# A change to a kernel

A Trainium2 kernel in Tile. Each change is traced through the code before it is run; then its result is given, and at the end why.

## The inputs

From the reference program:

~~~python
D_MODEL = 1024
BATCH = 1
SEQ = 1024
DEPTH = 1
GRID_W = 64
CTX_LEN = 256
N_MIXERS = 2
N_A_LAYERS = (DEPTH + N_MIXERS - 1) // N_MIXERS
N_B_LAYERS = DEPTH // N_MIXERS
POOL_WINDOWS = (2, 4, 8, 16)
POOL_GROUPS = 4
POOL_GROUP_DIM = D_MODEL // POOL_GROUPS
NA_HEADS = 16
NA_HEAD_DIM = D_MODEL // NA_HEADS
WIN_H = 8
WIN_W = 16
COL_BAND = 2 * WIN_W
D_FF = 2816
CONV_W = 3
ADA_CHUNKS = 6
EPS = 1e-6
NEG_INF = -1e30
kernel_name = 'hybrid_pool_natten_dit_block'
_drawn_inputs = setup_inputs
def setup_inputs(seed: int = 0) -> dict:
    key = jax.random.key(seed)
    ks = jax.random.split(key, 19)
    D = D_MODEL
    G = POOL_GROUP_DIM
    def nrm(k, shape, s):
        return jax.random.normal(k, shape, jnp.float32) * s
    return {
        'x': nrm(ks[0], (BATCH, SEQ, D), 1.0),
        'c': nrm(ks[1], (BATCH, D), 1.0),
        'ctx': nrm(ks[2], (BATCH, CTX_LEN, D), 1.0),
        'c_ctx': nrm(ks[3], (D,), 1.0),
        'ada_w': nrm(ks[4], (DEPTH, D, ADA_CHUNKS * D), 0.5 * D ** -0.5),
        'ada_b': nrm(ks[5], (DEPTH, ADA_CHUNKS * D), 0.02),
        'mix_pre_g': 1.0 + nrm(ks[6], (DEPTH, D), 0.05),
        'mix_post_g': 1.0 + nrm(ks[7], (DEPTH, D), 0.05),
        'ffn_pre_g': 1.0 + nrm(ks[8], (DEPTH, D), 0.05),
        'ffn_post_g': 1.0 + nrm(ks[9], (DEPTH, D), 0.05),
        'pool_w': nrm(ks[10], (N_A_LAYERS, POOL_GROUPS, G, G), G ** -0.5),
        'pool_scale': 1.0 + nrm(ks[11], (N_A_LAYERS, D), 0.1),
        'na_w_qkv': nrm(ks[12], (N_B_LAYERS, D, 3 * D), D ** -0.5),
        'na_w_o': nrm(ks[13], (N_B_LAYERS, D, D), D ** -0.5),
        'na_rpb': nrm(ks[14], (N_B_LAYERS, NA_HEADS, 2 * WIN_H - 1, 2 * WIN_W - 1), 0.5),
        'ffn_w_up': nrm(ks[15], (DEPTH, D, 2 * D_FF), D ** -0.5),
        'ffn_conv_w': nrm(ks[16], (DEPTH, CONV_W, 2 * D_FF), CONV_W ** -0.5),
        'ffn_conv_b': nrm(ks[17], (DEPTH, 2 * D_FF), 0.02),
        'ffn_w_down': nrm(ks[18], (DEPTH, D_FF, D), D_FF ** -0.5),
    }
def setup_inputs(seed=0):
    import zlib
    import numpy as np
    out = dict(_drawn_inputs(seed))
    spreads = {}
    factors = {'mix_pre_g': 3.61,
     'mix_post_g': 3.759,
     'ffn_pre_g': 3.001,
     'ffn_post_g': 3.77,
     'ffn_conv_b': 7.456}
    for name, (base, spread) in spreads.items():
        noise = np.random.default_rng([zlib.crc32(name.encode()), seed]).standard_normal(out[name].shape)
        drawn = base * np.exp(spread * noise) if base else spread * noise
        out[name] = __import__('jax').numpy.asarray(drawn.astype(out[name].dtype))
    for name, factor in factors.items():
        out[name] = (out[name] * factor).astype(out[name].dtype)
    return out
~~~

## The kernel

This version passes the check below. Lines that stand in the diff are not repeated here, as marked.

~~~python
from contextlib import ExitStack
import concourse.bass as bass
import concourse.tile as tile
from concourse import mybir
from concourse.masks import make_identity
# ... lines 6 to 11 stand in the diff
PSUM = bass.MemoryType.PSUM
DRAM = bass.MemoryType.DRAM
# ... lines 14 to 298 stand in the diff
    tin = np.arange(P)[:, None]
    for g, w in enumerate((2, 4, 8, 16)):
        to = np.arange(BW)[None] - ED
        band[:, g] = ((tin >= to - w // 2) & (tin < to + w // 2)) * np.float32(1.0 / w)
        band[:, g] -= (tin == to)
        for e, t in ((0, np.arange(ED)[None]), (1, np.arange(T - ED, T)[None])):
            ti = tin + (0 if e == 0 else T - P)
            lo, hi = np.maximum(t - w // 2, 0), np.minimum(t + w // 2, T)
            edge[:, e, g] = ((ti >= lo) & (ti < hi)) * (1.0 / (hi - lo)).astype(np.float32)
            edge[:, e, g] -= (ti == t)
    return band.reshape(P, G * BW), edge
def kernel(**inputs):
    import numpy as np
    import concourse.bacc as bacc
    from concourse.bass_utils import run_bass_kernel_spmd
    i = {k: np.asarray(v) for k, v in inputs.items()}
    def col(v):
        return v.reshape(-1, P).T
    band, edge = _bands(np)
# ... lines 318 to 327 stand in the diff
        "gains_r": np.concatenate([i["pool_scale"][:1], i["mix_post_g"], i["ffn_post_g"]], 0),
        "pool_w": pw,
        "band": band,
        "band_e": edge,
        "w_up": i["ffn_w_up"][0].reshape(NK, P, 2 * NF, P).transpose(2, 1, 0, 3),
        "conv": conv.reshape(4, 2 * NF, P).transpose(2, 1, 0),
        "w_down": i["ffn_w_down"][0].reshape(NF, P, D),
    }
    arrays = {f"in_{k}": np.ascontiguousarray(v) for k, v in arrays.items()}
    nc = bacc.Bacc("TRN2", target_bir_lowering=False, num_devices=1)
    args = [nc.dram_tensor(k, v.shape, mybir.dt.from_np(v.dtype), kind="ExternalInput").ap()
            for k, v in arrays.items()]
    args.append(nc.dram_tensor("out_x", (T, D), F32, kind="ExternalOutput").ap())
    with tile.TileContext(nc) as tc:
        pool_ffn_block(tc, *args)
    r = run_bass_kernel_spmd(nc, [arrays], core_ids=[0])
    return r.results[0]["out_x"].reshape(1, T, D)
~~~

## The check

Each version is built for the chip and then run in the instruction-level simulator with its race detector on. The run must end, and the outputs must be finite and agree with the reference within bounds. A version can fail by a data race, a semaphore race, a deadlock, NaN or inf, wrong values, a read of memory that it has not written, or a refusal by the build. The simulator fills memory that was never written with NaN and refuses most reads of bytes that still belong to an earlier tile. Tile gives a tile its slot at its first write; tiles of one tag take their slots in the order in which the code first writes them, while other ready work may be reordered; a deadlock over slots is found when the kernel is built. The race detector takes semaphore waits and drains, with what follows from them, as order. Queue order serves between TensorE's matmuls and transposes, except in the row-tile case below; on another engine it does not order a compute instruction's write after an earlier compute instruction's read, whatever the distance. It also counts as data races, when nothing orders them, two engines on one PSUM bank and 32-partition quadrant, reads included; two matmuls from different row tiles of one tiling mode into one bank and quadrant; and two Pool instructions in which different Q7 cores both read or both write the same 16 partitions, the cores being counted from each operand's start partition. A wait on an engine's compute instruction covers its earlier compute instructions. Most reads of SBUF or PSUM bytes last written under another tensor's name are refused, padding included.

## Change 1, to the kernel above

~~~diff
--- before.py
+++ after.py
@@ -6,6 +6,7 @@
 from concourse._compat import with_exitstack
 F32 = mybir.dt.float32
 F32R = mybir.dt.float32r
+BF16 = mybir.dt.bfloat16
 AF = mybir.ActivationFunctionType
 ALU = mybir.AluOpType
 AX = mybir.AxisListType
@@ -14,285 +15,639 @@
 P = 128
 D = 1024
 T = 1024
+H = 512
 NK = D // P
 NT = T // P
 FF = 2816
 NF = FF // P
+NH = NF // 2
 G = 4
 BW = 144
 ED = 8
 EPS = 1e-6
-GROUPS = ((0, 1, 2), (3, 4, 5), (6, 7))
+NPAGE = 44
+NRAW = 6
+NPLAIN = 2
 @with_exitstack
-def pool_ffn_block(ctx, tc, x, c_cols, ada, ada_bc, ada_br, gains_c, gains_r, pool_w,
+def pool_ffn_block(ctx, tc, x, c_cols, ada, ada2, ada_bc, ada_br, gains_c, gains_r, pool_w,
                    band, band_e, w_up, conv, w_down, out):
     nc = tc.nc
     V, A, PL, PE = nc.vector, nc.scalar, nc.gpsimd, nc.tensor
     const = ctx.enter_context(tc.tile_pool(name="const", bufs=1))
     small = ctx.enter_context(tc.tile_pool(name="small", bufs=4))
-    pages = ctx.enter_context(tc.tile_pool(name="pages", bufs=49))
+    pages = ctx.enter_context(tc.tile_pool(name="pages", bufs=1))
     psum = ctx.enter_context(tc.tile_pool(name="psum", bufs=4, space=PSUM))
     dram = ctx.enter_context(tc.tile_pool(name="dram", bufs=1, space=DRAM))
+    ctx.enter_context(tc.manual_schedule())
     def page(name, dt=F32):
-        return pages.tile([P, 1024], dt, name=name, tag="page")
+        return pages.tile([P, 1024], dt, name=name, tag="page", bufs=NPAGE)
+    def rawt(name):
+        return pages.tile([P, 1024], F32, name=name, tag="raw", bufs=NRAW)
     def pst(name):
         return psum.tile([P, 1024], F32, name=name, tag="ps")
-    def load(ap, name):
-        t = page(name)
+    def load(ap, name, mk=page):
+        t = mk(name)
         nc.sync.dma_start(out=t, in_=ap)
         return t
-    def split(src, hi_eng, name):
-        hi = page(name + "_hi", F32R)
-        lo = page(name + "_lo", F32R)
-        if hi_eng is A:
-            A.copy(hi, src)
-        else:
-            hi_eng.tensor_copy(hi, src)
-        V.tensor_tensor(lo, src, hi.bitcast(F32), ALU.subtract)
-        return hi, lo
     def cst(name, shape):
         return const.tile(shape, F32, name=name, tag=name)
-    cc = cst("cc", [P, NK])
+    def sub(o, a, b):
+        V.tensor_tensor(o, a, b, ALU.subtract)
+    def split2(src, name):
+        hi, lo = page(name + "_hi", F32R), page(name + "_lo", F32R)
+        A.copy(hi, src)
+        sub(lo, src, hi.bitcast(F32))
+        return hi, lo
+    def split1(src, name, eng=None):
+        t = page(name + "_hl", F32R)
+        if eng is V:
+            V.tensor_copy(t[:, 0:H], src)
+        else:
+            A.copy(t[:, 0:H], src)
+        sub(t[:, H:2 * H], src, t[:, 0:H].bitcast(F32))
+        return t[:, 0:H], t[:, H:2 * H]
+    def half(hl, i):
+        return tuple(t[:, i * H:(i + 1) * H] for t in hl)
+    todo = []
+    def at(t):
+        return lambda fn: todo.append((t, len(todo), fn))
+    def run_todo():
+        for _, _, fn in sorted(todo, key=lambda e: e[:2]):
+            fn()
+        todo.clear()
+    cc, abc, gc = cst("cc", [P, NK]), cst("abc", [P, 4, NK]), cst("gc", [P, 2, NK])
+    bnde, cv = cst("bnde", [P, 2, G, ED]), cst("cv", [P, 2 * NF, 4])
+    ident, ones = cst("ident", [P, P]), cst("ones", [P, P])
+    eps, mhalf = cst("eps", [P, 1]), cst("mhalf", [P, 1])
+    sc, th = cst("sc", [P, NK]), cst("th", [P, NK])
+    z, zs = cst("z", [P, 2, G, ED]), cst("zs", [P, 2, NK, ED])
+    sc1, sh1 = cst("sc1", [P, NK]), cst("sh1", [P, NK])
+    a2, sh2 = cst("a2", [P, NK]), cst("sh2", [P, NK])
     nc.sync.dma_start(out=cc, in_=c_cols)
-    bnd = cst("bnd", [P, G * BW])
-    nc.sync.dma_start(out=bnd, in_=band)
-    xt = [load(x[j * P:(j + 1) * P], f"x{j}") for j in range(NT)]
-    bnde = cst("bnde", [P, 2, G, ED])
-    nc.sync.dma_start(out=bnde, in_=band_e)
-    abc = cst("abc", [P, 4, NK])
-    nc.sync.dma_start(out=abc, in_=ada_bc)
-    gc = cst("gc", [P, 2, NK])
-    nc.sync.dma_start(out=gc, in_=gains_c)
-    cv = cst("cv", [P, 2 * NF, 4])
-    ident = cst("ident", [P, P])
+    V.memset(ones, 1.0)
+    V.memset(eps, EPS)
+    V.memset(mhalf, -0.5)
+    def row_load(row, name):
+        t = page(name)
+        V.memset(t, 0.0)
+        nc.sync.dma_start(out=t[0:1, :], in_=row)
+        return t
+    psr0 = row_load(gains_r[0:1], "psr0")
+    g10 = row_load(gains_r[1:2], "g10")
+    acc_g = row_load(ada_br[0:1], "acc_g")
+    for t, a in ((bnde, band_e), (abc, ada_bc), (gc, gains_c)):
+        nc.sync.dma_start(out=t, in_=a)
     make_identity(nc, ident)
-    ones = cst("ones", [P, P])
-    V.memset(ones, 1.0)
-    sc = cst("sc", [P, NK])
-    th = cst("th", [P, NK])
     A.activation(th, cc, AF.Tanh, scale=0.5)
     V.tensor_scalar(th, th, 0.5, 0.5, ALU.mult, ALU.add)
     V.tensor_tensor(sc, th, cc, ALU.mult)
-    eps = cst("eps", [P, 1])
-    V.memset(eps, EPS)
-    mhalf = cst("mhalf", [P, 1])
-    V.memset(mhalf, -0.5)
     def rstd_of(src, name):
-        junk = page("junk")
+        junk = pages.tile([P, 1024], BF16, name="junk", tag="junk", bufs=1)
         ms = small.tile([P, 1], F32, name=name + "m", tag="ms")
         A.activation(junk, src, AF.Square, scale=1.0 / 32.0, accum_out=ms)
         r = small.tile([P, 1], F32, name=name + "r", tag="rs")
         PL.tensor_tensor(r, ms, eps, ALU.add)
         PL.tensor_tensor(r, r, mhalf, ALU.pow)
         return r
-    def matvec(chunk, name, bias_row=None):
-        acc = page(name + "_acc")
-        if bias_row is not None:
-            V.memset(acc, 0.0)
-            nc.sync.dma_start(out=acc[0:1, :], in_=bias_row)
+    def row_bcast(acc, q):
+        for h in range(2):
+            PE.matmul(q[:, h * H:(h + 1) * H], ones, acc[:, h * H:(h + 1) * H], start=True, stop=True)
+    def mac(acc, w, k, first):
+        if first:
+            V.tensor_scalar(acc, w, sc[:, k:k + 1], None, ALU.mult)
+        else:
+            V.scalar_tensor_tensor(acc, w, sc[:, k:k + 1], acc, ALU.mult, ALU.add)
+    def col_sums(acc, n, r, bias, q=None):
+        q = (pst("csum") if q is None else q).rearrange("p (a b) -> p a b", b=P)
+        for k in range(n):
+            PE.transpose(q[:, k, :], acc[:, k * P:(k + 1) * P], ident)
+        V.tensor_reduce(r, q[:, 0:n, :], AX.X, ALU.add)
+        V.tensor_tensor(r, r, bias, ALU.add)
+    st_ = {}
+    def matvec(chunk, acc, times, fresh, lead=7.0):
         for k in range(NK):
-            w = load(ada[chunk, :, k, :], name + "_w")
-            if k == 0 and bias_row is None:
-                V.tensor_scalar(acc, w, sc[:, 0:1], None, ALU.mult)
+            def ld(k=k):
+                st_[chunk, k] = load(ada[chunk, :, k, :], "ada_w", rawt)
+            def go(k=k):
+                if k == 0 and fresh:
+                    st_[acc] = page("acc")
+                mac(st_[acc], st_.pop((chunk, k)), k, k == 0 and fresh)
+            at(times[k] - lead)(ld)
+            at(times[k])(go)
+    U = 1.46
+    st_["g1"] = acc_g
+    tsc = [3 + U * (k + 1) for k in range(NK)]
+    matvec(1, "sc1", tsc, True)
+    def head_rows():
+        q = pst("psq")
+        row_bcast(psr0, q)
+        st_["psr"] = page("psr")
+        A.copy(st_["psr"], q)
+        q = pst("g1q")
+        row_bcast(g10, q)
+        st_["gr"] = page("gr")
+        A.copy(st_["gr"], q)
+        q = pst("zq")
+        PE.matmul(q[:, 0:2 * G * ED], ones, bnde.rearrange("p a g e -> p (a g e)"), start=True, stop=True)
+        A.copy(z.rearrange("p a g e -> p (a g e)"), q[:, 0:2 * G * ED])
+    at(4)(head_rows)
+    pw, wa, xt, bj, dt, de = {}, {}, {}, {}, {}, {}
+    def ld_band():
+        st_["band"] = page("bnd")
+        nc.sync.dma_start(out=st_["band"][:, 0:G * BW], in_=band)
+    at(8.5)(ld_band)
+    for i in range(2):
+        def ld(i=i):
+            pw[i] = load(pool_w[:, i], f"pw{i}")
+        at(9 + i)(ld)
+    def a1_fin():
+        col_sums(st_.pop("sc1"), NK, sc1, abc[:, 1, :])
+        V.scalar_tensor_tensor(sc1, sc1, 1.0, gc[:, 0, :], ALU.add, ALU.mult)
+    at(16)(a1_fin)
+    a1 = sc1
+    def wa_fin(i):
+        v = pw[i].rearrange("p (g k c) -> p g k c", g=2, k=2)
+        s = st_["psr"].rearrange("p (g c) -> p g c", g=G)[:, 2 * i:2 * i + 2, None, :]
+        V.tensor_tensor(v, v, s.to_broadcast([P, 2, 2, 256]), ALU.mult)
+        wa[i] = page("pwa")
+        for gk in range(4):
+            ss = slice(gk * 256, (gk + 1) * 256)
+            V.tensor_scalar(wa[i][:, ss], pw[i][:, ss], a1[:, 4 * i + gk:4 * i + gk + 1], None, ALU.mult)
+    at(18.5)(lambda: wa_fin(0))
+    at(20)(lambda: wa_fin(1))
+    order = ["x0", "x1", "g0", "x2", "g1", "x3", "g2", "x4", "g3", "x5", "g4", "x6", "g5", "x7", "g6", "g7"]
+    arr = {n: 18.5 + U * (p + 1) for p, n in enumerate(order)}
+    matvec(2, "g1", [arr[f"g{k}"] for k in range(NK)], False)
+    PQ = {}
+    for j in range(NT):
+        def ld(j=j):
+            xt[j] = load(x[j * P:(j + 1) * P], f"x{j}")
+        def bands(j=j):
+            r = rstd_of(xt[j], f"rx{j}")
+            b = page(f"band{j}")
+            bnd = st_["band"]
+            PL.tensor_scalar(b[:, 0:G * BW], bnd[:, 0:G * BW], r, 0.0, ALU.mult, ALU.add)
+            bv = b[:, 0:G * BW].rearrange("p (g w) -> p g w", g=G)
+            if j == 0:
+                PL.tensor_scalar(bv[:, :, ED:2 * ED], bnde[:, 0], r, 0.0, ALU.mult, ALU.add)
+            if j == NT - 1:
+                PL.tensor_scalar(bv[:, :, P:P + ED], bnde[:, 1], r, 0.0, ALU.mult, ALU.add)
+            bj[j] = bv
+        at(arr[f"x{j}"] - 7)(ld)
+        at(arr[f"x{j}"])(bands)
+    def pool_mm(q, h, g, cx, j, first, last):
+        ch = (2 * g + cx) * P
+        o = j * P - ED
+        lo, hi = max(o, h * H), min(j * P + P + ED, h * H + H)
+        PE.matmul(q[:, cx * H + lo - h * H:cx * H + hi - h * H], xt[j][:, ch:ch + P], bj[j][:, g, lo - o:hi - o],
+                  start=first, stop=last, skip_group_check=True)
+    def evac(h, g, q):
+        dt[h, g] = page("dt")
+        A.copy(dt[h, g], q)
+    def pool0(j):
+        for g in range(G):
+            if j == 0:
+                PQ[g] = pst("dq")
+            for cx in range(2):
+                pool_mm(PQ[g], 0, g, cx, j, j == 0, j == 4)
+            if j == 4:
+                evac(0, g, PQ[g])
+    for j in range(5):
+        at(arr[f"x{j}"] + 2)(lambda j=j: pool0(j))
+    def pool1(g):
+        q = pst("dq")
+        for cx in range(2):
+            for j in range(3, 8):
+                pool_mm(q, 1, g, cx, j, j == 3, j == 7)
+        evac(1, g, q)
+    for g in range(G):
+        at(arr["x7"] + 2.5 + 2 * g)(lambda g=g: pool1(g))
+    def edge(e):
+        t = page("de").rearrange("p (a b) -> p a b", b=P)
+        e0 = 0 if e == 0 else 384
+        for g in range(G):
+            dv = dt[e, g].rearrange("p (a b) -> p a b", b=H)[:, :, e0:e0 + P]
+            V.tensor_tensor(t[:, 2 * g:2 * g + 2, :], dv,
+                            a1[:, 2 * g:2 * g + 2, None].to_broadcast([P, 2, P]), ALU.mult)
+        te = t[:, :, 0:ED] if e == 0 else t[:, :, P - ED:P]
+        V.tensor_tensor(te, te, zs[:, e], ALU.add)
+        de[e] = t
+    def g1_fin():
+        q = pst("g1s")
+        row_bcast(st_.pop("g1"), q)
+        V.tensor_tensor(st_["gr"], q, st_["gr"], ALU.mult)
+    at(arr["g7"] + 1.5)(g1_fin)
+    tsh = [arr["g7"] + U * (k + 1) for k in range(NK)]
+    matvec(0, "sh1", tsh, True)
+    def sh1_fin():
+        col_sums(st_.pop("sh1"), NK, sh1, abc[:, 0, :])
+        for e in range(2):
+            V.tensor_tensor(zs[:, e].rearrange("p (g k) e -> p g k e", k=2),
+                            z[:, e, :, None, :].to_broadcast([P, G, 2, ED]),
+                            sh1.rearrange("p (g k) -> p g k", k=2)[:, :, :, None].to_broadcast([P, G, 2, ED]),
+                            ALU.mult)
+            edge(e)
+    at(tsh[7] + 1.5)(sh1_fin)
+    x1d = [dram.tile([P, D], F32, name=f"x1d{j}", tag=f"x1d{j}") for j in range(NT)]
+    ut, yq, xn, rr = {}, {}, {}, {}
+    def ymm(j):
+        h, tl = j // 4, (j % 4) * P
+        q = yq[j] = pst("yq")
+        for g in range(G):
+            for k in range(2):
+                ct = 2 * g + k
+                ws = slice(((g % 2) * 2 + k) * 256, ((g % 2) * 2 + k + 1) * 256)
+                if j in (0, NT - 1):
+                    lt, rt = de[h][:, ct, :], pw[g // 2][:, ws]
+                else:
+                    lt, rt = dt[h, g][:, k * H + tl:k * H + tl + P], wa[g // 2][:, ws]
+                PE.matmul(q[:, g * 256:(g + 1) * 256], lt, rt, start=(k == 0 and g % 2 == 0), stop=(k == 1),
+                          skip_group_check=True)
+        rr[j] = rstd_of(q, f"ry{j}")
+    def resid(j):
+        t = page("ty")
+        V.scalar_tensor_tensor(t, yq.pop(j), rr[j], st_["gr"], ALU.mult, ALU.mult)
+        PL.tensor_tensor(xt[j], xt[j], t, ALU.add)
+    def renorm(j):
+        rr[j] = rstd_of(xt[j], f"rz{j}")
+        xn[j] = page("xn")
+        PL.tensor_scalar(xn[j], xt[j], rr[j], 0.0, ALU.mult, ALU.add)
+        nc.sync.dma_start(out=x1d[j], in_=xt[j])
+    def transp(h):
+        for cp in range(4):
+            tq = pst("tq")
+            for c in range(2):
+                for jj in range(4):
+                    PE.transpose(tq[:, c * H + jj * P:c * H + (jj + 1) * P],
+                                 xn[4 * h + jj][:, (2 * cp + c) * P:(2 * cp + c + 1) * P], ident)
+            ut[cp, h] = page("ut")
+            A.copy(ut[cp, h], tq)
+    ty = {1: 35, 2: 38.5, 3: 46, 4: 51.5, 5: 55, 0: tsh[7] + 5, 6: tsh[7] + 8.5, 7: tsh[7] + 12}
+    ready = arr["g7"] + 4
+    for n, j in enumerate((1, 2, 3, 4, 5, 0, 6, 7)):
+        at(ty[j])(lambda j=j: ymm(j))
+        b = max(ready, ty[j] + 5)
+        ready = b + 2.5
+        at(b)(lambda j=j: resid(j))
+        at(b + 4)(lambda j=j: renorm(j))
+    at(ty[0] + 16)(lambda: transp(0))
+    at(ty[7] + 16)(lambda: transp(1))
+    aop, araw = {}, {}
+    def raw_up(f):
+        araw[f] = load(w_up[f].rearrange("p k f -> p (k f)"), "wup", rawt)
+    def hi2(src, key):
+        t = page("hi", F32R)
+        A.copy(t, src)
+        st_[key] = t
+    def lo2(src, key):
+        hi = st_.pop(key)
+        lo = page("lo", F32R)
+        sub(lo, src, hi.bitcast(F32))
+        return hi, lo
+    plain = {}
+    traw = {0: 65, 1: 66.5, NF: 68, NF + 1: 69.5}
+    for f, t in traw.items():
+        at(t - 7)(lambda f=f: raw_up(f))
+        def go(f=f):
+            hi2(araw[f], "p")
+            plain[f] = lo2(araw.pop(f), "p")
+        at(t + 2)(go)
+    def mod_half(n, hf, times):
+        for kk in range(4):
+            def ld(kk=kk):
+                st_["a2w", n, hf, kk] = load(ada2[n, hf, :, kk], "ada2w", rawt)
+            def go(kk=kk):
+                w = st_.pop(("a2w", n, hf, kk))
+                if kk == 0:
+                    st_["acc2", n, hf] = page("acc2")
+                acc = st_["acc2", n, hf][:, 0:H]
+                for k in range(2):
+                    mac(acc, w[:, k * H:(k + 1) * H], 2 * kk + k, kk + k == 0)
+            at(times[kk] - 7)(ld)
+            at(times[kk])(go)
+        def fin():
+            s = slice(4 * hf, 4 * hf + 4)
+            r = a2 if n == 0 else sh2
+            col_sums(st_.pop(("acc2", n, hf)), 4, r[:, s], abc[:, 3 - n, s],
+                     hq[NF + n][:, H:] if hf else None)
+            if n == 0:
+                V.scalar_tensor_tensor(r[:, s], r[:, s], 1.0, gc[:, 1, s], ALU.add, ALU.mult)
+        at(times[3] + 1)(fin)
+    for hf, t0 in ((0, 70), (1, 85)):
+        mod_half(0, hf, [t0 + U * (k + 1) for k in range(4)])
+        mod_half(1, hf, [t0 + U * (k + 5) for k in range(4)])
+    bop = {}
+    def modulate(cp, h):
+        for c in range(2):
+            k = 2 * cp + c
+            s = slice(c * H, (c + 1) * H)
+            A.activation(ut[cp, h][:, s], ut[cp, h][:, s], AF.Identity, bias=sh2[:, k:k + 1], scale=a2[:, k:k + 1])
+    def b_split(src, name, cp):
+        hi2(src, "b")
+        bop[name, cp] = lo2(src, "b")
+    def bx(name, k):
+        hi, lo = bop[name, k // 2]
+        s = slice((k % 2) * H, (k % 2 + 1) * H)
+        return hi[:, s], lo[:, s]
+    def prod(o, a, b, start, stop, ks=range(4)):
+        for k in ks:
+            (ah, al), (bh, bl) = a, bx(b, k)
+            s = slice(k * P, (k + 1) * P)
+            PE.matmul(o, ah[:, s], bh, start=start and k == 0, stop=False, skip_group_check=True)
+            PE.matmul(o, ah[:, s], bl, start=False, stop=False, skip_group_check=True)
+            PE.matmul(o, al[:, s], bh, start=False, stop=stop and k == 3, skip_group_check=True)
+    def halves(hl, i):
+        return tuple(t[:, i * H:(i + 1) * H] for t in hl)
+    pf = [0, 1, NF, NF + 1]
+    hq = {}
+    def plain_mm(hf, kh, cps):
+        b = ("11", "12")[hf] if kh == 0 else ("21", "22")[hf]
+        for cp in cps:
+            for f in pf:
+                if f not in hq:
+                    hq[f] = pst("hq")
+                prod(hq[f][:, hf * H:(hf + 1) * H], halves(plain[f], kh), b, kh == 0, kh == 1,
+                     (2 * cp, 2 * cp + 1))
+    def half0(kh, cp):
+        c = 2 * kh + cp
+        modulate(c, 0)
+        b_split(ut[c, 0], ("11", "21")[kh], cp)
+        plain_mm(0, kh, (cp,))
+    t0 = {0: 84, 1: 98.5}
+    for kh in range(2):
+        for cp in range(2):
+            at(t0[kh] + 2 * cp)(lambda kh=kh, cp=cp: half0(kh, cp))
+    def half1(kh, cp):
+        c = 2 * kh + cp
+        modulate(c, 1)
+        b_split(ut[c, 1], ("12", "22")[kh], cp)
+    for kh in range(2):
+        for cp in range(2):
+            at(103 + 4 * kh + 2 * cp)(lambda kh=kh, cp=cp: half1(kh, cp))
+    def t_sum(cp):
+        u11, u12, u21, u22 = ut[cp, 0], ut[cp, 1], ut[cp + 2, 0], ut[cp + 2, 1]
+        t3 = page("t3")
+        sub(t3, u22, u12)
+        sub(u12, u12, u11)
+        sub(u22, u22, u12)
+        sub(u21, u21, u22)
+        st_["ts", cp] = {"t1": u12, "t2": u22, "t3": t3, "t4": u21}
+    run_todo()
+    nc.sync.dma_start(out=cv, in_=conv)
+    gd = [dram.tile([P, T], F32, name=f"gd{f}", tag=f"gd{f}") for f in range(NF)]
+    def conv_a(hs, f):
+        t = page("cv")
+        A.activation(t, hs, AF.Identity, bias=cv[:, f, 3:4], scale=cv[:, f, 1:2])
+        return t
+    def conv_v(t, hs, f):
+        V.scalar_tensor_tensor(t[:, 1:T], hs[:, 0:T - 1], cv[:, f, 0:1], t[:, 1:T], ALU.mult, ALU.add)
+        V.scalar_tensor_tensor(t[:, 0:T - 1], hs[:, 1:T], cv[:, f, 2:3], t[:, 0:T - 1], ALU.mult, ALU.add)
+    def gate_mul(i, tg, tv):
+        V.tensor_tensor(tv, tg, tv, ALU.mult)
+        nc.sync.dma_start(out=gd[i], in_=tv)
+    def a_sums1(i):
+        rg, rv = araw[i], araw[NF + i]
+        s12 = st_["s12"] = page("s12")
+        V.tensor_tensor(s12[:, 0:H], rv[:, 0:H], rv[:, H:], ALU.add)
+        sub(s12[:, H:], s12[:, 0:H], rg[:, 0:H])
+    def a_sums2(i):
+        rg, rv, s12 = araw[i], araw[NF + i], st_["s12"]
+        s34 = st_["s34"] = page("s34")
+        sub(s34[:, 0:H], rg[:, 0:H], rv[:, 0:H])
+        sub(s34[:, H:], rg[:, H:], s12[:, H:])
+    def a_gate_lo(i):
+        hl = lo2(araw[i], "g")
+        aop[i, "11"], aop[i, "12"] = halves(hl, 0), halves(hl, 1)
+    def a_s_lo(i, s, a, b):
+        hl = lo2(st_.pop(s), "h" + s)
+        aop[i, a], aop[i, b] = halves(hl, 0), halves(hl, 1)
+    def a22_hi(i):
+        t = st_["a22"] = page("a22", F32R)
+        A.copy(t[:, 0:H], araw[NF + i][:, H:])
+    def a22_lo(i):
+        t = st_.pop("a22")
+        sub(t[:, H:], araw[NF + i][:, H:], t[:, 0:H].bitcast(F32))
+        aop[i, "22"] = (t[:, 0:H], t[:, H:])
+    def a_all(i):
+        hi2(araw[i], "g")
+        a_sums1(i)
+        a_gate_lo(i)
+        hi2(st_["s12"], "hs12")
+        a_sums2(i)
+        a_s_lo(i, "s12", "s1", "s2")
+        hi2(st_["s34"], "hs34")
+        a_s_lo(i, "s34", "s3", "s4")
+        a22_hi(i)
+        a22_lo(i)
+    for i in (NPLAIN, NPLAIN + 1):
+        raw_up(i)
+        raw_up(NF + i)
+    plain_mm(1, 0, (0, 1))
+    plain_mm(1, 1, (0, 1))
+    for cp in range(2):
+        t_sum(cp)
+        for t in ("t2", "t1", "t3", "t4"):
+            b_split(st_["ts", cp][t], t, cp)
+        bop.pop(("12", cp))
+    a_all(NPLAIN)
+    for i in range(NPLAIN):
+        hg, hv = hq[i], hq[NF + i]
+        tg = conv_a(hg, i)
+        conv_v(tg, hg, i)
+        A.activation(tg, tg, AF.Gelu_apprx_tanh)
+        tv = conv_a(hv, NF + i)
+        conv_v(tv, hv, NF + i)
+        gate_mul(i, tg, tv)
+    pend = None
+    zt = None
+    for i in range(NPLAIN, NF):
+        n = i + 1 if i + 1 < NF else None
+        if i + 2 < NF:
+            raw_up(i + 2)
+            raw_up(NF + i + 2)
+        xy = pst("xy")
+        X, Y = xy[:, 0:H], xy[:, H:]
+        if i % 2 == 0:
+            zt = pst("zt")
+        Z = zt[:, (i % 2) * H:(i % 2 + 1) * H]
+        prod(X, aop.pop((i, "11")), "11", True, True)
+        if n:
+            a_sums1(n)
+        if pend:
+            pi, phg, phv, ptg, pX = pend
+            A.copy(phv[:, 0:H], pX)
+            tv = conv_a(phv, NF + pi)
+            A.activation(ptg, ptg, AF.Gelu_apprx_tanh)
+            conv_v(tv, phv, NF + pi)
+        prod(Y, aop.pop((i, "12")), "21", True, True)
+        if pend:
+            gate_mul(pi, ptg, tv)
+        hg, hv = page("hg"), page("hv")
+        A.copy(hg[:, 0:H], X)
+        if n:
+            a_sums2(n)
+            hi2(araw[n], "g")
+        prod(X, aop.pop((i, "s2")), "t2", False, True)
+        V.tensor_tensor(hg[:, 0:H], Y, hg[:, 0:H], ALU.add)
+        if n:
+            a_gate_lo(n)
+        prod(Z, aop.pop((i, "s1")), "t1", i % 2 == 0 or True, True)
+        A.copy(hg[:, H:], X)
+        if n:
+            hi2(st_["s12"], "hs12")
+            a_s_lo(n, "s12", "s1", "s2")
+        prod(X, aop.pop((i, "s3")), "t3", False, True)
+        A.copy(hv[:, H:], Z)
+        if n:
+            hi2(st_["s34"], "hs34")
+            a_s_lo(n, "s34", "s3", "s4")
+        prod(Z, aop.pop((i, "s4")), "22", False, True)
+        V.tensor_tensor(hv[:, H:], X, hv[:, H:], ALU.add)
+        if n:
+            a22_hi(n)
+            a22_lo(n)
+        prod(X, aop.pop((i, "22")), "t4", False, True)
+        V.tensor_tensor(hg[:, H:], Z, hg[:, H:], ALU.add)
+        tg = conv_a(hg, i)
+        conv_v(tg, hg, i)
+        pend = (i, hg, hv, tg, X)
+    def up_tail():
+        pi, phg, phv, ptg, pX = pend
+        A.copy(phv[:, 0:H], pX)
+        tv = conv_a(phv, NF + pi)
+        A.activation(ptg, ptg, AF.Gelu_apprx_tanh)
+        conv_v(tv, phv, NF + pi)
+        gate_mul(pi, ptg, tv)
+    def gblk(t, c, r, k, f):
+        nc.sync.dma_start(out=t[:, c * H:(c + 1) * H], in_=gd[f + k * NH][:, r * H:(r + 1) * H])
+    def wblk(t, c, k, n, f):
+        nc.sync.dma_start(out=t[:, c * H:(c + 1) * H], in_=w_down[f + k * NH][:, n * H:(n + 1) * H])
+    r1, st, lds = {}, {}, {}
+    ca, cb = {}, {}
+    def loads(p, f):
+        if p == 1:
+            t = r1[f] = page("r1")
+            gblk(t, 0, 0, 0, f)
+            wblk(t, 1, 0, 0, f)
+            u = None
+        elif p == 5:
+            t, u = page("st"), rawt("u5")
+            st[f] = t
+            gblk(t, 0, 1, 1, f)
+            wblk(t, 1, 0, 1, f)
+            gblk(u, 0, 1, 0, f)
+        elif p == 6:
+            t, u = st[f], rawt("u6")
+            wblk(u, 1, 1, 1, f)
+        elif p == 7:
+            t, u = rawt("u7"), rawt("u7b")
+            gblk(t, 0, 1, 0, f)
+            wblk(t, 1, 0, 1, f)
+            wblk(u, 1, 1, 1, f)
+        else:
+            t, u = rawt("u3"), None
+            if p == 4:
+                gblk(t, 0, 1, 1, f)
             else:
-                V.scalar_tensor_tensor(acc, w, sc[:, k:k + 1], acc, ALU.mult, ALU.add)
-        return acc
-    def cols(chunk, slot, name):
-        acc = matvec(chunk, name)
-        q = pst(name + "_q").rearrange("p (a b) -> p a b", b=P)
-        for k in range(NK):
-            PE.transpose(q[:, k, :], acc[:, k * P:(k + 1) * P], ident)
-        r = cst(name, [P, NK])
-        V.tensor_reduce(r, q, AX.X, ALU.add)
-        V.tensor_tensor(r, r, abc[:, slot, :], ALU.add)
-        return r
-    def rows(chunk, gain_row, bias_row, name):
-        acc = matvec(chunk, name, bias_row)
-        gb = load(gain_row.broadcast_to([P, D]), name + "_g")
-        q = pst(name + "_q")
-        for h in range(2):
-            PE.matmul(q[:, h * 512:(h + 1) * 512], ones, acc[:, h * 512:(h + 1) * 512],
-                      start=True, stop=True)
-        V.tensor_tensor(gb, q, gb, ALU.mult)
-        return gb
-    zq = pst("zq")
-    z = cst("z", [P, 2, G, ED])
-    PE.matmul(zq[:, 0:2 * G * ED], ones, bnde.rearrange("p a g e -> p (a g e)"), start=True, stop=True)
-    V.tensor_copy(z.rearrange("p a g e -> p (a g e)"), zq[:, 0:2 * G * ED])
-    bj = []
-    for j in range(NT):
-        r = rstd_of(xt[j], f"rx{j}")
-        b = page(f"band{j}")
-        PL.tensor_scalar(b[:, 0:G * BW], bnd, r, 0.0, ALU.mult, ALU.add)
-        bv = b[:, 0:G * BW].rearrange("p (g w) -> p g w", g=G)
-        if j == 0:
-            PL.tensor_scalar(bv[:, :, ED:2 * ED], bnde[:, 0], r, 0.0, ALU.mult, ALU.add)
-        if j == NT - 1:
-            PL.tensor_scalar(bv[:, :, P:P + ED], bnde[:, 1], r, 0.0, ALU.mult, ALU.add)
-        bj.append(bv)
-    dhi, dlo = {}, {}
-    de = [page("de0"), page("de1")]
-    for h in range(2):
-        for g in range(G):
-            q = pst("dq")
-            js = range(0, 5) if h == 0 else range(3, 8)
-            for cc_ in range(2):
-                ch = (2 * g + cc_) * P
-                first = True
-                for j in js:
-                    lo = max(j * P - ED, h * 512)
-                    hi = min(j * P + P + ED, h * 512 + 512)
-                    o = j * P - ED
-                    PE.matmul(q[:, cc_ * 512 + lo - h * 512:cc_ * 512 + hi - h * 512],
-                              xt[j][:, ch:ch + P], bj[j][:, g, lo - o:hi - o],
-                              start=first, stop=(j == js[-1]), skip_group_check=True)
-                    first = False
-            hi_t, lo_t = split(q, A, f"d{h}{g}")
-            dhi[h, g], dlo[h, g] = hi_t, lo_t
-            e0 = 0 if h == 0 else 384
-            A.copy(de[h].rearrange("p (a b) -> p a b", b=P)[:, 2 * g:2 * g + 2, :],
-                   q.rearrange("p (a b) -> p a b", b=512)[:, :, e0:e0 + P])
-    a1 = cols(1, 1, "sc1")
-    V.scalar_tensor_tensor(a1, a1, 1.0, gc[:, 0, :], ALU.add, ALU.mult)
-    pw = [load(pool_w[:, i], f"pw{i}") for i in range(2)]
-    psr = load(gains_r[0:1].broadcast_to([P, D]), "psr")
-    whi, wlo = [], []
-    for i in range(2):
-        v = pw[i].rearrange("p (g k c) -> p g k c", g=2, k=2)
-        s = psr.rearrange("p (g c) -> p g c", g=G)[:, 2 * i:2 * i + 2, None, :]
-        V.tensor_tensor(v, v, s.to_broadcast([P, 2, 2, 256]), ALU.mult)
-        t = page("pwa")
-        for gk in range(4):
-            V.tensor_scalar(t[:, gk * 256:(gk + 1) * 256], pw[i][:, gk * 256:(gk + 1) * 256],
-                            a1[:, 4 * i + gk:4 * i + gk + 1], None, ALU.mult)
-        a, b = split(t, A, f"w{i}")
-        whi.append(a)
-        wlo.append(b)
-    g1 = rows(2, gains_r[1:2], ada_br[0:1], "g1")
-    sh1 = cols(0, 0, "sh1")
-    for e in range(2):
-        for k in range(NK):
-            dv = de[e][:, k * P:(k + 1) * P]
-            V.tensor_scalar(dv, dv, a1[:, k:k + 1], None, ALU.mult)
-            dd = dv[:, 0:ED] if e == 0 else dv[:, P - ED:P]
-            V.scalar_tensor_tensor(dd, z[:, e, k // 2, :], sh1[:, k:k + 1], dd, ALU.mult, ALU.add)
-    a2 = cols(4, 3, "sc2")
-    V.scalar_tensor_tensor(a2, a2, 1.0, gc[:, 1, :], ALU.add, ALU.mult)
-    sh2 = cols(3, 2, "sh2")
-    x1d = [dram.tile([P, D], F32, name=f"x1d{j}", tag=f"x1d{j}") for j in range(NT)]
-    uhi, ulo, uf = {}, {}, {}
-    xn = {}
-    for pos, j in enumerate((1, 2, 3, 0, 4, 5, 6, 7)):
-        h = j // 4
-        tl = (j % 4) * P
-        q = pst("yq")
-        for g in range(G):
-            o = q[:, g * 256:(g + 1) * 256]
-            if j in (0, NT - 1):
-                for k in range(2):
-                    ct = 2 * g + k
-                    PE.matmul(o, de[h][:, ct * P:(ct + 1) * P],
-                              pw[g // 2][:, ((g % 2) * 2 + k) * 256:((g % 2) * 2 + k + 1) * 256],
-                              start=(k == 0 and g % 2 == 0), stop=(k == 1), skip_group_check=True)
-            else:
-                n = 0
-                for k in range(2):
-                    dh = dhi[h, g][:, k * 512 + tl:k * 512 + tl + P]
-                    dl = dlo[h, g][:, k * 512 + tl:k * 512 + tl + P]
-                    ws = slice(((g % 2) * 2 + k) * 256, ((g % 2) * 2 + k + 1) * 256)
-                    for lt, rt in ((dh, whi), (dh, wlo), (dl, whi)):
-                        PE.matmul(o, lt, rt[g // 2][:, ws], start=(n == 0 and g % 2 == 0), stop=(n == 5),
-                                  skip_group_check=True)
-                        n += 1
-        r = rstd_of(q, f"ry{j}")
-        t = page("ty")
-        V.scalar_tensor_tensor(t, q, r, g1, ALU.mult, ALU.mult)
-        V.tensor_tensor(xt[j], xt[j], t, ALU.add)
-        nc.gpsimd.dma_start(out=x1d[j], in_=xt[j])
-        r = rstd_of(xt[j], f"rz{j}")
-        xn[j] = page("xn")
-        V.tensor_scalar(xn[j], xt[j], r, None, ALU.mult)
-        if pos % 2 == 1:
-            j0, j1 = ((1, 2) if pos == 1 else (0, 3)) if h == 0 else (j - 1, j)
-            for cq in range(2):
-                tq = pst("tq").rearrange("p (a b) -> p a b", a=4)
-                for a in range(4):
-                    ct = 4 * cq + a
-                    for jj, jx in enumerate((j0, j1)):
-                        PE.transpose(tq[:, a, jj * P:(jj + 1) * P], xn[jx][:, ct * P:(ct + 1) * P], ident)
-                for a in range(4):
-                    ct = 4 * cq + a
-                    cp, cx = ct // 2, ct % 2
-                    if (h, cp) not in uf:
-                        uf[h, cp] = page("uf")
-                        uhi[h, cp] = page("uhi", F32R)
-                        ulo[h, cp] = page("ulo", F32R)
-                    uv = uf[h, cp].rearrange("p (c t) -> p c t", c=2)
-                    if j1 == j0 + 1:
-                        A.activation(uv[:, cx, (j0 % 4) * P:(j0 % 4) * P + 256], tq[:, a, :], AF.Identity,
-                                     bias=sh2[:, ct:ct + 1], scale=a2[:, ct:ct + 1])
-                    else:
-                        A.activation(uv[:, cx, :].rearrange("p (s t) -> p s t", t=P)[:, 0:4:3, :],
-                                     tq[:, a, :].rearrange("p (s t) -> p s t", t=P), AF.Identity,
-                                     bias=sh2[:, ct:ct + 1], scale=a2[:, ct:ct + 1])
-                if pos % 4 == 3:
-                    for cp in (2 * cq, 2 * cq + 1):
-                        V.tensor_copy(uhi[h, cp], uf[h, cp])
-                        V.tensor_tensor(ulo[h, cp], uf[h, cp], uhi[h, cp].bitcast(F32), ALU.subtract)
-    nc.sync.dma_start(out=cv, in_=conv)
-    def up_w(f):
-        raw = load(w_up[f].rearrange("p k f -> p (k f)"), "wup")
-        return split(raw, A, "wup")
-    def up_k(q, w, k):
-        hi, lo = w
-        ks = slice(k * P, (k + 1) * P)
-        for lt, ut, st, sp in ((hi, uhi, k == 0, False), (hi, ulo, False, False), (lo, uhi, False, k == NK - 1)):
-            for h in range(2):
-                PE.matmul(q[:, h * 512:(h + 1) * 512], lt[:, ks], ut[h, k // 2][:, (k % 2) * 512:(k % 2 + 1) * 512],
-                          start=st, stop=sp)
-    def conv3(q, f, name):
-        t = page(name)
-        A.activation(t, q, AF.Identity, bias=cv[:, f, 3:4], scale=cv[:, f, 1:2])
-        V.scalar_tensor_tensor(t[:, 1:T], q[:, 0:T - 1], cv[:, f, 0:1], t[:, 1:T], ALU.mult, ALU.add)
-        V.scalar_tensor_tensor(t[:, 0:T - 1], q[:, 1:T], cv[:, f, 2:3], t[:, 0:T - 1], ALU.mult, ALU.add)
-        return t
-    gs = []
-    for i in range(NF):
-        wg, wv = up_w(i), up_w(NF + i)
-        hg, hv = pst("hg"), pst("hv")
-        for k in range(NK):
-            up_k(hg, wg, k)
-        for k in range(NK):
-            up_k(hv, wv, k)
-        tg = conv3(hg, i, "tg")
-        A.activation(tg, tg, AF.Gelu_apprx_tanh)
-        tv = conv3(hv, NF + i, "tv")
-        V.tensor_tensor(tv, tg, tv, ALU.mult)
-        gs.append(tv)
-    g2 = rows(5, gains_r[2:3], ada_br[1:2], "g2")
-    for grp in GROUPS:
-        n = len(grp) * P
-        t0 = grp[0] * P
-        qs = [pst("oq") for _ in grp]
-        x1 = [load(x1d[j], "x1") for j in grp]
-        for f in range(NF):
-            wh, wl = split(load(w_down[f], "wdn"), A, "wdn")
-            gh = page("gh", F32R)
-            gl = page("gl", F32R)
-            A.copy(gh[:, 0:n], gs[f][:, t0:t0 + n])
-            V.tensor_tensor(gl[:, 0:n], gs[f][:, t0:t0 + n], gh[:, 0:n].bitcast(F32), ALU.subtract)
-            for m in range(len(grp)):
-                ts = slice(m * P, (m + 1) * P)
-                for lt, rt, st, sp in ((gh, wh, f == 0, False), (gh, wl, False, False), (gl, wh, False, f == NF - 1)):
-                    for h in range(2):
-                        hs = slice(h * 512, (h + 1) * 512)
-                        PE.matmul(qs[m][:, hs], lt[:, ts], rt[:, hs], start=st, stop=sp)
-        for m, j in enumerate(grp):
-            r = rstd_of(qs[m], f"ro{j}")
-            t = page("to")
-            V.scalar_tensor_tensor(t, qs[m], r, g2, ALU.mult, ALU.mult)
-            V.tensor_tensor(t, t, x1[m], ALU.add)
-            nc.sync.dma_start(out=out[j * P:(j + 1) * P], in_=t)
+                gblk(t, 0, 0, 1, f)
+            wblk(t, 1, 1, 1 if p == 3 else 0, f)
+        lds[p, f] = (t, u)
+    def operand(p, f):
+        t, u = lds.pop((p, f))
+        if p == 5:
+            V.tensor_tensor(t[:, 0:H], t[:, 0:H], u[:, 0:H], ALU.add)
+            sub(t[:, H:], t[:, H:], r1[f][:, H:])
+        elif p == 6:
+            sub(t[:, 0:H], t[:, 0:H], r1[f][:, 0:H])
+            sub(t[:, H:], u[:, H:], t[:, H:])
+        elif p == 3:
+            sub(t[:, 0:H], t[:, 0:H], st[f][:, 0:H])
+        elif p == 7:
+            sub(t[:, 0:H], r1.pop(f)[:, 0:H], t[:, 0:H])
+            sub(t[:, H:], u[:, H:], t[:, H:])
+        elif p == 4:
+            sub(t[:, H:], t[:, H:], st.pop(f)[:, H:])
+        hi2(t, "o")
+        return lo2(t, "o")
+    def mm(o, hl, m, start, stop):
+        hi, lo = hl
+        ms = slice(m * P, (m + 1) * P)
+        PE.matmul(o, hi[:, ms], hi[:, H:], start=start, stop=False, skip_group_check=True)
+        PE.matmul(o, hi[:, ms], lo[:, H:], start=False, stop=False, skip_group_check=True)
+        PE.matmul(o, lo[:, ms], hi[:, H:], start=False, stop=stop, skip_group_check=True)
+    def bank(q, m):
+        return q[m // 2][:, (m % 2) * H:(m % 2 + 1) * H]
+    def epilogue(ct, j, x1):
+        r = rstd_of(ct, f"ro{j}")
+        V.scalar_tensor_tensor(ct, ct, r, g2, ALU.mult, ALU.mult)
+        V.tensor_tensor(ct, ct, x1, ALU.add)
+        nc.sync.dma_start(out=out[j * P:(j + 1) * P], in_=ct)
+    steps = [(p, f) for p in (1, 5, 6, 3, 7, 2, 4) for f in range(NH)]
+    LA, OA = 4, 2
+    ops = {}
+    for s in range(LA):
+        loads(*steps[s])
+    up_tail()
+    for s in range(OA):
+        ops[steps[s]] = operand(*steps[s])
+    q = None
+    for s, (p, f) in enumerate(steps):
+        if s + LA < len(steps):
+            loads(*steps[s + LA])
+        if s + OA < len(steps):
+            ops[steps[s + OA]] = operand(*steps[s + OA])
+        if p == 2 and f < NK:
+            if f == 0:
+                acc = page("acc_g2")
+                V.memset(acc, 0.0)
+                nc.sync.dma_start(out=acc[0:1, :], in_=ada_br[1:2])
+                gr2 = row_load(gains_r[2:3], "g20")
+            mac(acc, load(ada[5, :, f, :], "ada_g2", rawt), f, False)
+        if p == 4:
+            continue
+        if f == 0:
+            if p == 1:
+                xq = [pst("xq") for _ in range(2)]
+            if p in (5, 2):
+                zq = [pst("zq") for _ in range(2)]
+            q = xq if p in (1, 6, 7) else zq
+        for m in range(4):
+            mm(bank(q, m), ops[p, f], m, p in (1, 5, 2) and f == 0, f == NH - 1)
+        del ops[p, f]
+        if f < NH - 1:
+            continue
+        for m in range(4):
+            b = bank(q, m)
+            if p == 1:
+                ca[m] = page("ca")
+                A.copy(ca[m][:, 0:H], b)
+            elif p == 5:
+                cb[m] = page("cb")
+                A.copy(cb[m][:, H:], b)
+            elif p == 6:
+                A.copy(ca[m][:, H:], b)
+            elif p == 3:
+                V.tensor_tensor(ca[m][:, H:], b, ca[m][:, H:], ALU.add)
+            elif p == 7:
+                V.tensor_tensor(cb[m][:, H:], b, cb[m][:, H:], ALU.add)
+            elif p == 2:
+                V.tensor_tensor(ca[m][:, 0:H], b, ca[m][:, 0:H], ALU.add)
+    gq, gq2 = pst("gq"), pst("gq2")
+    row_bcast(gr2, gq)
+    row_bcast(acc, gq2)
+    g2 = page("g2")
+    A.copy(g2, gq)
+    V.tensor_tensor(g2, gq2, g2, ALU.mult)
+    x1 = {}
+    for m in range(4):
+        for j in (m, m + 4):
+            x1[j] = load(x1d[j], "x1")
+        b = bank(xq, m)
+        for f in range(NH):
+            mm(b, ops[4, f], m, False, f == NH - 1)
+        epilogue(ca[m], m, x1[m])
+        A.copy(cb[m][:, 0:H], b)
+        epilogue(cb[m], m + 4, x1[m + 4])
 def _bands(np):
     band = np.zeros((P, G, BW), np.float32)
     edge = np.zeros((P, 2, G, ED), np.float32)
@@ -318,10 +673,12 @@
     ab = i["ada_b"][0].reshape(6, D)
     pw = i["pool_w"][0].reshape(G, 2, P, 256).transpose(2, 0, 1, 3).reshape(P, 2, 1024)
     conv = np.concatenate([i["ffn_conv_w"][0], i["ffn_conv_b"]], 0)
+    ada = i["ada_w"][0].reshape(NK, P, 6, D).transpose(2, 1, 0, 3)
     arrays = {
         "x": i["x"][0],
         "c_cols": col(i["c"][0]),
-        "ada": i["ada_w"][0].reshape(NK, P, 6, D).transpose(2, 1, 0, 3),
+        "ada": ada,
+        "ada2": ada[[4, 3]].reshape(2, P, 4, 2, 2, 512).transpose(0, 4, 1, 2, 3, 5).reshape(2, 2, P, 4, 1024),
         "ada_bc": np.stack([col(ab[k]) for k in (0, 1, 3, 4)], 1),
         "ada_br": ab[[2, 5]],
         "gains_c": np.stack([col(i["mix_pre_g"][0]), col(i["ffn_pre_g"][0])], 1),
~~~

### Trace

1. Hunks in order.
 - Constants: `BF16`, `H`, `NH`, `NPAGE = 44`, `NRAW = 6` and `NPLAIN` are added.
 - Pools: tags "page" (44), "raw" (6), "junk" (1, bf16) and "ps" (4 tiles of two banks), plus `tc.manual_schedule()`.
 - Head: a time-sorted `todo` list orders the ada matvecs, pool mixer, residual, renorm, transposes and modulation.
 - Up projection: two plain column pairs, then seven Winograd products per pair; `gd` goes to DRAM.
 - Down projection: seven passes over 11 steps, `xq`/`zq` banks, epilogue.
 - Host: `ada2` is added.

2. SBUF space. Pages 44*4096 = 180224, raw 24576 and junk 2048 give 206848. The constants, padded to 32 B, are cc 32, abc 128, gc 64, bnde 256, cv 704, ident 512, ones 512, eps and mhalf 64, sc and th 64, z 256, zs 512, and four of 32 = 128: 3232. The small pool holds 2*4*32 = 256. The total is 210336 against about 208 KiB (the usable figure of the Trainium skill's "SBUF — State Buffer"). It fits by about 2,500 bytes. PSUM is 4*4096 = 16 KiB, exactly full.

3. Raw slots in the head. Is six enough? Loads lead by 7 at spacing 1.46, so at most 5 are live. The tight place is `traw`: loads at 58, 59.5, 61, 62.5 and uses at 67, 68.5, 70, 71.5. `mod_half` loads at 64.46 and 65.92 make 6. 67 frees one, 67.38 takes it; 68.5/68.84 and 70/70.3 repeat this; 71.46 frees the first ada2 tile. The maximum is 6, never 7.

4. PSUM slots in the head. `PQ` holds four tiles from 21.96 (`arr["x0"] + 2`) to 32.18. No other `pst` lies there: `a1_fin` is at 16, the first `ymm` at 35. At 41.44, yq1 and yq2 are live with one dq. At 43.36 `g1_fin` takes one transient tile. yq1 ends at 45.86, before `ymm(3)` at 46. `sh1_fin` at 55.04 meets yq4, yq5 and its own. `hq` takes all four at 84; `transp(1)` is at 81.54 and the last `csum` at 82.68. Later `fin` calls, at 91.84 and 97.68, use `hq[NF + n][:, H:]`, keys 22 and 23, existing since 84. That second bank is unused until `plain_mm(1, 0, ...)`, whose `start` clears it. No slot cycle appears.

5. Are head values written before use? `a1_fin` 16 precedes `wa_fin` 18.5. `evac(0, g)` at 32.18 precedes `ymm(1)` at 35. The last `pool1` at 47.44 precedes `ymm(4)` at 51.5 and `edge(1)` at 55.04. `ymm(0)` at 58.54 follows `edge`. `renorm(0)` at 67.54 precedes `transp(0)` at 74.54, and `renorm(7)` at 74.54 precedes `transp(1)`. `modulate` at 84 and 86 reads columns 0..3, finished at 82.68; at 98.5 and 100.5 it reads 4..7, finished at 97.68. Row tiles are memset whole before the one-row DMA, so the `ones` product reads no NaN.

6. Accumulation bits in `pool0`. For each g and cx the start comes at j = 0 in its own bank; later j overlap by 16 columns and add, while untouched columns overwrite. j = 4 covers 504..511. For h = 1, j = 3 starts with 512..519. The Trainium skill's "PSUM — Partial Sum Buffer" states this add-or-overwrite rule. In `ymm`, g = 1 and g = 3 lack a start but write columns whose bits the even group cleared.

7. `ada2`: (2,P,4,2,2,512) transposed by (0,4,1,2,3,5) gives chunk, column half, P, kk, then two k of 512. `mac` takes `2 * kk + k`; chunk 4 pairs with `abc` slot 3 and chunk 3 with slot 2. Correct.

8. Up algebra. `t_sum`: t3 = B22-B12, t1 = B12-B11, t2 = B22-t1, t4 = B21-t2. `a_sums`: S1 = A21+A22, S2 = S1-A11, S3 = A11-A21, S4 = A12-S2. X runs A11B11, +S2t2, +S3t3, +A22t4; Z is S1t1, then +S4B22. hg low = X+Y; hg high = U2 + Z after S4; hv high = U3+S1t1; hv low = the final X, copied next trip. All four blocks match. `stop=True` followed by `start=False` keeps the bits. "21" and "22" are split before `t_sum` overwrites their `ut` pages.

9. Page count at the up loop. Operands "11", "21", "22" and t1..t4 take 7*2*2 = 28. A trip begins with 7 weight pages plus hv and tg of the pending one: 37. s12 and tv raise it to 39. After Y it falls to 34 with the gate done. Then hg, s34, hi and lo reach 38; the s12 and s34 splits with hv reach 40, the peak. Before the loop, plain 8 + ut 8 + bop 16 + acc2 2 = 34. Raw holds 4. PSUM holds the previous xy, the new xy and zt: 3. The last trip has n = None and skips every preparation; `up_tail` finishes index 21.

10. Down algebra. Pass 1 r1 = [A11|B11]. Pass 5: [A22+A21 | B12-B11]. Pass 6 in place: [S2 | B22-T1]. Pass 3: A12-S2 with B22. Pass 7: A11-A21 with B22-B12. Pass 2: A12, B21. Pass 4: A22, B21-T2. xq receives 1, 6, 7, 4; zq receives 5, 3, then restarts for 2. The copies give C11 = P1+P2, C12 = U2+P5+P3, C22 = P5+U3 and C21 = xq last. Token tiles m and m+4 fit ca and cb.

11. Down slots. At a load, steps s+2..s+4 are pending; pass 7 has two raws each, so 6, exactly the limit. `ada_g2` comes after operand s+2, with two other raws pending. Pages: r1 11 + st 11 + ca 4 + cb 4 + operands 6 = 36. At the end: pass-4 operands 22, ca/cb 8, g2 1, x1 8 = 39, and acc/gr2 are finished. PSUM: xq 2 and gq, gq2 after zq ends. The first four loads, before `up_tail`, read gd[0..3], already written; gd[21] is read only in pass 5.

12. Legality. GpSimd operands (xt, xn, bands, ty) are all SBUF. Each Vector instruction has one PSUM tensor at most: `V.tensor_tensor(hg[:, 0:H], Y, hg[:, 0:H], ALU.add)`, `V.tensor_tensor(g2, gq2, g2, ALU.mult)`. The bf16 junk is SBUF and never read; `accum_out=ms` is F32, and the activation tables page of the Trainium skill says fp32 results are accumulated. Half-written raws u5, u6, u7b are read only on the written half. `rs` has 4 buffers with at most two ry held plus a transient.

13. Queue order. Every slot reused above was last accessed earlier in program order, so in-order issue yields no cycle. Reads of xt by DMA, and of x1d and gd, are tracked tiles. X and Z readers share a bank with later PE writes, which are tracked dependencies. How `manual_schedule` treats `make_identity` is not visible.

14. Weighing: no fault found. The riskiest access is the six-deep raw use in pass 7, closed by `LA, OA = 4, 2` (three steps of two). The thin SBUF margin and the unseen scheduling mode are the remaining doubts. A pass is expected.

Verdict before the run: it passes the check (chance of passing: 84 in 100).

### Result

The version passed the check.

## Why change 1 passed

A near version was refused by the build:

~~~text
ValueError: I-437: Engine Pool is invalid for TensorScalarPtr instruction. Must be DVE. A scalar_tensor_tensor runs only on the Vector engine (DVE), and the compiler refuses the program. Use nc.vector.scalar_tensor_tensor
  line 394, in pool_ffn_block: run_todo()
  line 76, in run_todo: fn()
  line 291, in <lambda>: at(b)(lambda j=j: resid(j))
  line 270, in resid: PL.scalar_tensor_tensor(xt[j], xt[j], 1.0, t, ALU.mult, ALU.add)
~~~

From that version to this one:

~~~diff
--- before.py
+++ after.py
@@ -118,6 +118,6 @@
         else:
             V.scalar_tensor_tensor(acc, w, sc[:, k:k + 1], acc, ALU.mult, ALU.add)
-    def col_sums(acc, n, r, bias):
-        q = pst("csum").rearrange("p (a b) -> p a b", b=P)
+    def col_sums(acc, n, r, bias, q=None):
+        q = (pst("csum") if q is None else q).rearrange("p (a b) -> p a b", b=P)
         for k in range(n):
             PE.transpose(q[:, k, :], acc[:, k * P:(k + 1) * P], ident)
@@ -268,5 +268,5 @@
         t = page("ty")
         V.scalar_tensor_tensor(t, yq.pop(j), rr[j], st_["gr"], ALU.mult, ALU.mult)
-        PL.scalar_tensor_tensor(xt[j], xt[j], 1.0, t, ALU.mult, ALU.add)
+        PL.tensor_tensor(xt[j], xt[j], t, ALU.add)
     def renorm(j):
         rr[j] = rstd_of(xt[j], f"rz{j}")
@@ -306,5 +306,5 @@
         return hi, lo
     plain = {}
-    traw = {0: 68, 1: 69.5, NF: 82, NF + 1: 83.5}
+    traw = {0: 65, 1: 66.5, NF: 68, NF + 1: 69.5}
     for f, t in traw.items():
         at(t - 7)(lambda f=f: raw_up(f))
@@ -329,5 +329,6 @@
             s = slice(4 * hf, 4 * hf + 4)
             r = a2 if n == 0 else sh2
-            col_sums(st_.pop(("acc2", n, hf)), 4, r[:, s], abc[:, 3 - n, s])
+            col_sums(st_.pop(("acc2", n, hf)), 4, r[:, s], abc[:, 3 - n, s],
+                     hq[NF + n][:, H:] if hf else None)
             if n == 0:
                 V.scalar_tensor_tensor(r[:, s], r[:, s], 1.0, gc[:, 1, s], ALU.add, ALU.mult)
~~~

The most fragile spot is the engine placement in `resid`. The change moves the residual add to GpSimd, while the earlier kernel ran `V.tensor_tensor(xt[j], xt[j], t, ALU.add)`. This version writes `PL.tensor_tensor(xt[j], xt[j], t, ALU.add)`. `xt[j]` and `ty` are SBUF pages, and the PSUM operand `yq.pop(j)` is consumed by the Vector instruction before it.

The near version had `PL.scalar_tensor_tensor(xt[j], xt[j], 1.0, t, ALU.mult, ALU.add)`. The build stopped there: "Engine Pool is invalid for TensorScalarPtr instruction. Must be DVE". The deciding rule comes from that message. Multiplying by 1.0 adds nothing, so the two-input add computes the same residual. The remaining `scalar_tensor_tensor` calls printed are all on `V`.

The capacity limits also hold. SBUF comes to 210336 bytes of about 208 KiB. The raw tag peaks at its six buffers in the head and in pass 7, where `LA, OA = 4, 2` leaves three steps of two tiles. The other differences from the near version, in timing and in the `csum` bank, were not shown faulty by its run, which ended at the refusal.

On a chip. No chip run of this version is shown, and a pass in the simulator leaves that open.

The trace in hindsight. The forecast was right. Steps 2, 3, 9 and 11 carried the capacity case. Step 12 checked GpSimd operands for memory, "all SBUF", but not whether Pool may run each instruction, which is what the near version failed on.

Step 9 is false in "acc2 2 = 34". The two hf = 1 accumulators live one after the other and end at 97.68, before the last `half1` split at 109, so the count there is 8 + 8 + 16 = 32. This is harmless against 44. Step 11 is loose in two places. `gd[21]` is first read in pass 5, not only there: passes 3, 2 and 4 read it too. Its "x1 8" counts all eight loads, while each trip over m loads two and uses them in that trip, so in program order the end holds at most 22 + 8 + 1 + 2 = 33 pages. Neither changes the verdict.

No step totals the pages of the mixer phase; the passing build settles that capacity. Step 13 names the unseen handling of `manual_schedule` and `make_identity`; the pass settles it for this check only.

To carry over. When elementwise work moves from Vector to GpSimd, check the instruction form as well as the operand memory: `scalar_tensor_tensor` is refused on Pool, while the plain `tensor_tensor` add on SBUF tiles built and passed here.
